# A change to a kernel

A Trainium2 kernel in raw Bass. Each change is traced through the code before it is run; then its result is given, and at the end why.

## The inputs

From the reference program:

~~~python
D_MODEL = 1024
BATCH = 1
SEQ = 256
DEPTH = 2
MLA_HEADS = 4
MLA_NOPE = 128
MLA_ROPE = 64
MLA_V = 128
MLA_Q_RANK = 384
MLA_KV_RANK = 256
ROPE_THETA = 10000.0
DIFF_HEADS = 4
DIFF_QK = 64
DIFF_V = 2 * DIFF_QK
MIX_WIDTH = MLA_HEADS * MLA_V + DIFF_HEADS * DIFF_V
IN_SIZES = (MLA_Q_RANK, MLA_KV_RANK, MLA_ROPE,
            DIFF_HEADS * 2 * DIFF_QK, DIFF_HEADS * 2 * DIFF_QK, DIFF_HEADS * DIFF_V)
IN_COLS = MLA_Q_RANK + MLA_KV_RANK + MLA_ROPE + 3 * DIFF_HEADS * 2 * DIFF_QK
NUM_BUCKETS = 32
MAX_DISTANCE = 128
D_FF_DENSE = 2816
N_EXPERTS = 8
TOP_K = 2
D_FF_EXPERT = 3584
N_DENSE = (DEPTH + 1) // 2
N_MOE = DEPTH // 2
DN_ALPHA = (2 * DEPTH) ** 0.25
DN_BETA = (8 * DEPTH) ** -0.25
BLOCK_Q = 128
PLE_DIM = 256
N_EVEN = (DEPTH + 1) // 2
N_ODD = DEPTH // 2
RG_WIDTH = 512
RG_BLOCKS = 8
RG_BLOCK = RG_WIDTH // RG_BLOCKS
RG_CONV = 4
RG_C = 8.0
ML_HEADS = 4
ML_HEAD_DIM = 128
ML_WIDTH = ML_HEADS * ML_HEAD_DIM
ML_CONV = 4
ML_CHUNK = 64
AT_HEADS = 16
def setup_inputs(seed=0):
    out = dict(first_inputs(seed))
    for name, value in second_inputs(seed + 1).items():
        if name != "x":
            out[name + "_2"] = value
    return out
def setup_inputs(seed=0):
    import zlib
    import numpy as np
    out = dict(_drawn_inputs(seed))
    spreads = {}
    factors = {'mla_q_norm': 8.0,
     'mla_kv_norm': 8.0,
     'diff_lambda': 2.745,
     'diff_norm': 6.262,
     'norm_ple_2': 5.795,
     'rg_b_a_2': 8.0,
     'rg_b_x_2': 8.0,
     'ml_conv_b_2': 7.6,
     'at_q_norm_2': 8.0,
     'at_k_norm_2': 8.0,
     'at_sinks_2': 52.279,
     'ff_conv_b_2': 4.494}
    for name, (base, spread) in spreads.items():
        noise = np.random.default_rng([zlib.crc32(name.encode()), seed]).standard_normal(out[name].shape)
        drawn = base * np.exp(spread * noise) if base else spread * noise
        out[name] = __import__('jax').numpy.asarray(drawn.astype(out[name].dtype))
    for name, factor in factors.items():
        out[name] = (out[name] * factor).astype(out[name].dtype)
    return out
~~~

## The kernel

This version passes the check below. Parts that the changes do not touch are left out, as marked.

~~~python
import math
from contextlib import ExitStack
import numpy as np
import concourse.bass as bass
from concourse import mybir
ALU = mybir.AluOpType
ACT = mybir.ActivationFunctionType
F = mybir.dt.float32
I32 = mybir.dt.int32
FR = mybir.dt.float32r
AX = mybir.AxisListType.X
MUL, ADD, SUB, MAX, MIN = ALU.mult, ALU.add, ALU.subtract, ALU.max, ALU.min
P = 128
# ... lines 14 to 23 left out
CONSTS = [("ident", 128), ("ones", 256), ("tri", 128), ("tril", 128), ("iota", 256), ("bd2", 2), ("rot", 128), ("anti", 128), ("fold", 128),
          ("maskM", 256), ("maskW", 256), ("cos1", 256), ("oh", 384), ("sel4", 512), ("tri8", 64), ("invf", 1),
          ("colw", 32), ("colh", 16), ("colm", 4)]
SMALLS = [("qn0", 3), ("qn1", 3), ("kvn0", 2), ("kvn1", 2), ("dn0", 1), ("dn1", 1),
# ... lines 28 to 30 left out
          ("lam", 4), ("mcw", 32), ("mcb", 8), ("mnorm", 4), ("aqn", 1), ("akn", 1), ("sinks", 16),
# ... lines 32 to 38 left out
def const_array():
# ... lines 40 to 60 left out
    put("rot", r)
# ... lines 62 to 97 left out
    def tick(self, *names):
        self.n += self.step
        self.name(*names)
        return self.sem, self.step
# ... lines 102 to 104 left out
    def of(self, name):
        return self.sem, (self.known.get(name, self.step) if self.draft else self.known[name])
# ... lines 107 to 206 left out
class Side:
    def __init__(self, sig, tag, w, slots):
        self.pe, self.act, self.dve, self.pool = (sig(f"{x}_done{tag}") for x in ("pe", "act", "dve", "pool"))
        self.w_hi, self.w_lo = sig(f"w_hi{tag}"), sig(f"w_lo{tag}")
        self.landed = [sig(f"w_landed{tag}{i}", 16) for i in range(slots)]
        self.w = w
        self.hi_at = self.lo_at = self.dma_at = 0
def program(nc, ctx, d, out, known, draft):
    T, V, A, G, Y = nc.tensor, nc.vector, nc.scalar, nc.gpsimd, nc.sync
    def sb(name, shape, dt=F):
        return ctx.enter_context(nc.sbuf_tensor(name, shape, dt))
    def sig(name, step=1):
        return Sig(ctx.enter_context(nc.semaphore(name)), step, known.setdefault(name, {}), draft)
# ... lines 220 to 234 left out
    CS = sb("CS", [P, 2, 256])
    SC = sb("SC", [P, 1024])
# ... lines 237 to 247 left out
    YHf = YH[:, 0:4, :].rearrange("p a b -> p (a b)")
    YLf = YL[:, 0:4, :].rearrange("p a b -> p (a b)")
    main = Side(sig, "", all_loads(d), NS + NX)
    more = Side(sig, "_again", again_loads(d), NS + NX)
    pe, act, dve, pool = main.pe, main.act, main.dve, main.pool
    un = main.w.un
    x_in = [sig(f"xT_landed{c}", 16) for c in range(4)]
    first_in = [[sig(f"first{m}_landed{c}", 16) for c in range(4)] for m in range(2)]
    distances_in = sig("distances_landed", 16)
    smalls_in, consts_in, pos_in = sig("smalls_landed", 16), sig("consts_landed", 16), sig("pos_landed", 16)
    ln0_in = sig("ln0_landed", 16)
    b_v_in = sig("bv_landed", 16)
    filled, sent, rows_in, rows_out = (sig(f"{x}_landed", 16) for x in ("fill", "sent", "rows_in", "rows_out"))
# ... lines 261 to 266 stand in the diff
        return CT[:, o:o + n]
    def S(name):
        o, n = soff[name]
        return SM[:, o:o + n]
    ident, ones = C("ident"), C("ones")[:, 0:128]
    def ar(o, *shape):
        n = int(np.prod(shape))
        assert o + n <= AREA
        w = AR[:, o:o + n]
        if len(shape) == 2:
            return w.rearrange("p (a b) -> p a b", a=shape[0])
        return w
    def flat(x):
        return x.rearrange("p a b -> p (a b)")
    def heads(x, h):
        return x.rearrange("p (h x) -> p h x", h=h)
    emptied = {b: [] for b in range(8)}
    def bk(b):
        return PSM[:, b, :]
    def pair(i):
        return PSM[:, 2 * i:2 * i + 2, :].rearrange("p a b -> p (a b)")
    def claim_bank(b, but=()):
# ... lines 289 to 293 left out
    def take(b):
        claim_bank(b)
        return bk(b)
# ... lines 297 to 299 left out
    def empties(b, *by):
        emptied[b] = list(by)
# ... lines 302 to 304 left out
    def hold_clock(b, n, first=None, second=None):
        ps, w, x = take(b), ones if first is None else first, C("ones") if second is None else second
# ... lines 307 to 315 left out
    def pe_added(b, n, t, h):
        ps = take(b)
        T.wait_ge(*added_in[n].of("all"))
# ... lines 319 to 326 left out
    def pool_added_load(n, l, t=None):
        q = d[f"pT{l}"].rearrange("(k p) n -> p k n", p=P)
        G.dma_start(ADD_Q[n], q if t is None else q[:, :, t * P:(t + 1) * P]).then_inc(*added_in[n].tick())
        G.dma_start(ADD_P[n], d[f"ple_p{l}"].rearrange("(k p) n -> p k n", p=P)).then_inc(*added_in[n].tick("all"))
    def pool_added_back(l):
        G.wait_ge(*added_out.of("all"))
        G.wait_ge(*dve.of(f"c{l}.h1"))
        G.dma_start(BACK_ROWS, PD[256 * l:256 * l + 256, :].rearrange("(t p) n -> p t n", p=P)).then_inc(*added_back[l].tick("all"))
# ... lines 335 to 357 left out
    def load_to(s, m):
        while s.dma_at < m:
# ... lines 360 to 373 left out
            for n, x in enumerate(src):
# ... lines 375 to 379 left out
    def load_first(m, c):
        src, _, _, q, _, _ = main.w.loads[m]
        Y.dma_start(RAW[:, q, :].rearrange("p (k x) -> p k x", k=8)[:, 2 * c:2 * c + 2, :], src[:, 2 * c:2 * c + 2, :]
                    ).then_inc(*first_in[m][c].tick("all"))
        main.dma_at = m + 1
    def hi_first(m, c):
        raw, hi, _ = first_piece(m, c)
        A.wait_ge(*first_in[m][c].of("all"))
# ... lines 388 to 411 left out
    def gemm_a(ps, s, n, c0, x, kn, xw=None):
# ... lines 413 to 438 left out
        T.matmul(ps, x[0], w[0], start=first, stop=False)
        T.matmul(ps, x[0], w[1], start=False, stop=False)
        return T.matmul(ps, x[1], w[0], start=False, stop=last)
# ... lines 442 to 454 left out
        ps = claim(ab[t])
# ... lines 456 to 516 left out
    def rsqrt2(y, val, x1, hv):
# ... lines 518 to 524 left out
        for _ in range(3):
            for n, c in enumerate(col):
# ... lines 527 to 529 left out
            for n, c in enumerate(col):
# ... lines 531 to 533 left out
    def pe_sums(name, i, groups, two):
        ps, hd = claim(i), 2 if two else 1
        w = len(groups) * hd
        for t in range(2):
            for n, chunks in enumerate(groups):
                for c, sq in enumerate(chunks):
                    x = T.matmul(ps[:, t * w + n * hd:t * w + (n + 1) * hd], sq[:, t * P:(t + 1) * P],
                                 C("bd2") if two else ones[:, 0:1], start=c == 0, stop=c == len(chunks) - 1)
        x.then_inc(*pe.tick(name))
        drained(i, (dve, name))
    def dve_scales(name, i, w, inv_n, eps, at=256):
        ps = pair(i)
        val, r, w1, w2 = (SC[:, o:o + 2 * w] for o in (at, at + 2 * w, at + 4 * w, at + 6 * w))
# ... lines 547 to 549 left out
        elif isinstance(inv_n, list):
            for n, (x, y) in enumerate(zip(inv_n, eps)):
# ... lines 552 to 558 left out
    def scales_at(w, at=256):
        return SC[:, at + 2 * w:at + 4 * w].rearrange("p (t n) -> p t n", t=2)
    COLS = SC[:, 640:896]
    def pe_cols(name, b, n, terms):
        ps = take(b)
        for i, (w, x) in enumerate(terms):
# ... lines 565 to 578 left out
    def spread(ps, r, n, hd):
        m = P // hd
        for t in range(2):
            for h in range(hd):
                x, o = r[:, t, hd * n + h:hd * n + h + 1].to_broadcast([P, m]), ps[h * m:(h + 1) * m, t * P:(t + 1) * P]
# ... lines 584 to 588 left out
    def dve_soft(st, u, L, bias_ap, scale, ps, W, sink=None):
        nm, sm, sk, r = (SC[:, 64 + 16 * (u % 8) + 4 * n:68 + 16 * (u % 8) + 4 * n] for n in range(4))
# ... lines 591 to 598 left out
        V.tensor_reduce(nm, L, AX, MAX, negate=True).then_inc(*dve.tick(f"{st}.m{u}"))
# ... lines 600 to 610 left out
    def act_soft(st, u, L, sink=False):
        nm, sm, sk = (SC[:, 64 + 16 * (u % 8) + 4 * n:68 + 16 * (u % 8) + 4 * n] for n in range(3))
# ... lines 613 to 619 left out
    def norm_tiles(t):
        o = 24 * t
        return SC[:, o:o + 12].rearrange("p (h s) -> p h s", h=2), SC[:, o + 12:o + 14], *(
            SC[:, o + n:o + n + 1] for n in (14, 15, 16, 17)), SC[:, o + 18:o + 20], SC[:, o + 20:o + 21]
# ... lines 624 to 648 left out
        A.activation(half(Z, t, 1), half(Z, t, 1), ACT.Identity, scale=y, bias=nb).then_inc(*act.tick(f"{st}.z{t}1"))
# ... lines 650 to 657 left out
        l, which = n // 2, n % 2 + 1
# ... lines 659 to 666 left out
        A.activation(half(Z, t, h), half(X, t, h), ACT.Square, scale=1.0 / 32, accum_out=ss[:, h:h + 1]
                     ).then_inc(*act.tick(f"{st}.sq{t}"))
    def pe_vector(name, i):
        ps = claim(i)
        for k in range(8):
            x = T.transpose(ps[:, k * P:(k + 1) * P], S(name)[:, k:k + 1].to_broadcast([P, P]), ident)
# ... lines 673 to 679 left out
    def pe_rows(st, Z, banks, t, between=None):
        for b in range(2):
            if b and between is not None:
                between()
            ps = take(banks[t][b])
# ... lines 685 to 700 left out
        A.activation(junk, half(X, t, b), ACT.Square, scale=1.0 / 32, accum_out=ss[:, b:b + 1]).then_inc(*act.tick(f"{st}.ms"))
# ... lines 702 to 746 left out
    def act_ln_turned(st, Z, ab, scale, bias):
# ... lines 748 to 752 left out
        act_vector("nm1", 1, flat(Tz))
# ... lines 754 to 835 left out
    LAM, DNL = SC[:, 200:212], SC[:, 220:221]
    STILL = ar(0, 256)
    def diff_cols(t):
        return (SC[:, 280 + 24 * t + 4 * n:284 + 24 * t + 4 * n] for n in range(5))
    def soft_cols(u):
        return (SC[:, 64 + 16 * u + 4 * n:68 + 16 * u + 4 * n] for n in range(4))
    def mask_m(W):
        return C("maskM")[:, 256 - W:256].unsqueeze(1).to_broadcast([P, 4, W])
    def pe_mixer(l):
        st = f"m{l}"
        U = un[f"{st}.in3"][0]
        def proj(n, b, xw=None):
            ps = take(b)
            for c in range(2):
                chunk(n, c, ps, xw if c == 0 else None)
        def chunk(n, c, ps, xw=None):
            u = un[f"{st}.in{n}"][c]
            gemm_a(ps[:, c * 256:(c + 1) * 256], main, u, 0, XX, 8, xw).then_inc(*pe.tick(("unit", u), f"{st}.in{n}"))
        def logits_diff(t):
            W = P * (t + 1)
            ps = [claim((1, 0)[c]) if t else take(c) for c in range(2)]
# ... lines 857 to 874 left out
        def first(m, b):
# ... lines 876 to 878 left out
            for c in range(4):
# ... lines 880 to 882 left out
                for h, u in enumerate(us):
# ... lines 884 to 893 left out
                if (m, c) == (0, 1):
                    T.wait_ge(*distances_in.of("all"))
                    T.matmul(take(4)[0:4, 0:384], S("relb")[0:32, :], C("oh")[0:32, :], start=True, stop=True
                             ).then_inc(*pe.tick("bias.r4"))
                    empties(4, (dve, "bias.r4"))
        def lam():
            T.wait_ge(*dve.of(f"{st}.lam"))
            T.matmul(take(5)[:, 0:2], C("ones")[0:64, 0:128], LAM[0:64, 0:2], start=True, stop=True).then_inc(*pe.tick(f"{st}.lam"))
# ... lines 902 to 921 left out
        if l == 0:
            T.wait_ge(*consts_in.of("all"))
            T.wait_ge(*smalls_in.of("all"))
# ... lines 925 to 927 left out
            for n in range(2):
                x = T.matmul(ps[:, n * 512:(n + 1) * 512], C("anti"), flat(CC[:, 2 * n:2 * n + 2, :]), start=True, stop=True)
            x.then_inc(*pe.tick("bias.tz"))
            drained(3, (dve, "bias.tz"))
        c4 = take(4)
# ... lines 933 to 940 left out
        c5 = take(5)
# ... lines 942 to 947 left out
        for n in range(2):
            for h, u in enumerate(un[f"{st}.dv{n}"]):
# ... lines 950 to 956 left out
                if (n, h) == (0, 1):
                    T.wait_ge(*act.of(f"{st}.sq2"))
                    pe_cols(f"{st}.ss", 1, 2, [(C("colm")[:, 2 * (c // 3):2 * (c // 3) + 2], SQC[:, c, :]) for c in range(5)])
                if (n, h) == (1, 0):
                    pe_cols_turned(f"{st}.ss", 1, f"{st}.ss")
                    T.wait_ge(*dve.of(f"{st}.E0"))
                    take(0)
# ... lines 964 to 968 left out
        ps = take(1)
        spread(ps[:, 0:256], scales_at(2), 1, 1)
        T.wait_ge(*dve.of(f"{st}.krt"))
        T.matmul(ps[:, 256:512], C("fold"), KRT, start=True, stop=True).then_inc(*pe.tick(f"{st}.sp"))
        empties(1, (act, f"{st}.kr"))
        def up(i, ws):
            ps = claim(i)
            for m, u in enumerate(un[f"{st}.uq{ws}"]):
# ... lines 977 to 990 left out
        def av_diff(t):
            ps = take(2 + t)
# ... lines 993 to 1008 left out
        ps = claim(0)
# ... lines 1010 to 1014 left out
        def turn_diff(t):
            ps = take(2 + t)
# ... lines 1017 to 1023 left out
        ps, w = claim(2), unit(main, uv)
# ... lines 1025 to 1039 left out
        take(6)
# ... lines 1041 to 1046 left out
        def av_mla(t, b):
            ps = take(b)
# ... lines 1049 to 1057 left out
        def turn0():
            take(7)
# ... lines 1060 to 1085 left out
    def act_mixer(l):
# ... lines 1087 to 1095 left out
        def latent(n, b):
# ... lines 1097 to 1101 left out
            for i, c in enumerate(cs):
                sc = S(f"qn{l}")[:, c:c + 1] if c < 3 else S(f"kvn{l}")[:, c - 3:c - 2]
# ... lines 1104 to 1106 left out
        if l:
            copy(flat(DQ[:, 0:2, :]), bk(0), f"{st}.dq0")
# ... lines 1109 to 1112 left out
        if l:
            copy(flat(DQ[:, 2:4, :]), bk(1), f"{st}.dq1")
# ... lines 1115 to 1125 left out
        copy(flat(DK[:, 2:4, :]), bk(3), f"{st}.dk1")
# ... lines 1127 to 1145 left out
        copy(flat(DPT[0]), bk(0), f"{st}.dPT0")
        hi_to(main, U + 22)
        A.wait_ge(*pe.of(f"{st}.dv"))
        copy(flat(DV), pair(1), f"{st}.dV")
# ... lines 1150 to 1154 left out
        copy(flat(DPT[1][:, 2:4, :]), bk(1), f"{st}.dPT1")
        A.wait_ge(*pe.of(f"{st}.uq0"))
        copy(flat(QT), pair(2), f"{st}.qT")
# ... lines 1158 to 1189 left out
        copy(flat(APT[0]), bk(7), f"{st}.aPT0")
# ... lines 1191 to 1196 left out
        copy(flat(APT[1][:, 2:4, :]), bk(1), f"{st}.aPT1")
        hi_to(main, un[f"{st}.o0"][0] + NU)
        values(1, 7)
        if l == 0:
            act_norm_x(f"{st}ln", ar(0, 2, 1024), (0, 3), S(f"g1{l}"), S(f"b1{l}"))
        else:
            act_ln_turned(f"{st}ln", ar(0, 2, 1024), (0, 3), S(f"g1{l}"), S(f"b1{l}"))
    def dve_mixer(l, xr):
        st, U = f"m{l}", un[f"m{l}.in3"][0]
        lam0 = 0.8 - 0.6 * math.exp(-0.3 * l)
        dl = S(f"dl{l}")
# ... lines 1208 to 1229 left out
        def latent(n, b):
            V.wait_ge(*act.of(f"{st}.yh{n}"))
            for i, c in enumerate((2 * n, 2 * n + 1) if n < 2 else (4,)):
                sc = S(f"qn{l}")[:, c:c + 1] if c < 3 else S(f"kvn{l}")[:, c - 3:c - 2]
                V.scalar_tensor_tensor(YL[:, c, :], bk(b)[:, i * 256:(i + 1) * 256], sc, YH[:, c, :].bitcast(F), MUL, SUB
                                       ).then_inc(*dve.tick(f"{st}.y{n}"))
        def lam():
            V.wait_ge(*smalls_in.of("all"))
            V.tensor_tensor(LAM[0:64, 0:1], dl[0:64, 0:1], dl[0:64, 1:2], MUL).then_inc(*dve.tick())
            V.tensor_tensor(LAM[0:64, 1:2], dl[0:64, 2:3], dl[0:64, 3:4], MUL).then_inc(*dve.tick(f"{st}.lam"))
            V.tensor_scalar(DNL, S(f"dn{l}"), 1.0 - lam0, None, MUL).then_inc(*dve.tick(f"{st}.dnl"))
# ... lines 1241 to 1254 left out
        V.tensor_copy(flat(DK[:, 0:2, :]), bk(2)).then_inc(*dve.tick(f"{st}.dk0"))
        lo_to(main, U + 11)
        if l == 0:
            V.wait_ge(*pe.of("bias.tz"))
            V.tensor_tensor(Tz[:, :, :], heads(pair(3), 4), C("maskM").unsqueeze(1).to_broadcast([P, 4, 256]), ADD
# ... lines 1260 to 1278 left out
        V.tensor_tensor(KRT, bk(6)[:, 256:512], C("cos1"), MUL).then_inc(*dve.tick(f"{st}.krt"))
        V.wait_ge(*pe.of(f"{st}.ss"))
        val, r, w1, w2 = (SC[:, o:o + 4] for o in (256, 260, 264, 268))
# ... lines 1282 to 1284 left out
        for n, (x, y) in enumerate(((192.0 / 384, 192e-6), (1.0 / 256, 1e-6))):
# ... lines 1286 to 1290 left out
        V.tensor_copy(flat(DPT[1][:, 0:2, :]), bk(0)).then_inc(*dve.tick(f"{st}.dPT1"))
# ... lines 1292 to 1310 left out
        V.tensor_tensor(QR, heads(pair(3), 4), C("cos1").unsqueeze(1).to_broadcast([P, 4, 256]), MUL).then_inc(*dve.tick(f"{st}.qR"))
        V.wait_ge(*pe.of(f"{st}.uk"))
        V.wait_ge(*act.of(f"{st}.kr"))
        V.tensor_tensor(KT, heads(pair(0), 4), KS.unsqueeze(1).to_broadcast([P, 4, 256]), MUL).then_inc(*dve.tick(f"{st}.kT"))
# ... lines 1315 to 1322 left out
        def normal(t):
# ... lines 1324 to 1327 left out
            V.tensor_tensor(AE[t], AE[t], r.unsqueeze(2).to_broadcast([P, 4, P * (t + 1)]), MUL).then_inc(*dve.tick(f"{st}.aE{t}"))
# ... lines 1329 to 1342 left out
        V.tensor_copy(flat(APT[1][:, 0:2, :]), bk(0)).then_inc(*dve.tick(f"{st}.aPT1"))
# ... lines 1344 to 1346 left out
        norm(f"{st}ln", ar(0, 2, 1024), (0, 3), S(f"g1{l}"), S(f"b1{l}"),
# ... lines 1348 to 1357 left out
    def pe_ffn(st, nj, xw, gu, yp, tail, turn, between={}, late=None):
# ... lines 1359 to 1366 left out
        def down(j):
# ... lines 1368 to 1371 left out
            for c, u in enumerate(un[f"{st}.d{j}"]):
# ... lines 1373 to 1377 left out
        for j in range(nj):
            for n, name in enumerate("gu"):
                claim(gu[n])
                if (j, n) == (0, 0) and st != "f0":
                    for c, u in enumerate(un[f"{st}.g0"]):
                        gemm_w(2 * gu[0] + c, main, u, None if c else xw, range(4))
                for c, u in enumerate(un[f"{st}.{name}{j}"]):
# ... lines 1385 to 1444 left out
    def dve_hidden(st, j, gu):
        h, q, _, hh, hl = ffn_tiles(j)
        V.wait_ge(*act.of(f"{st}.g{j}"))
        if st != "f0":
            V.tensor_tensor(heads(q, 2), heads(q, 2), RB.unsqueeze(1).to_broadcast([P, 2, 256]), MUL).then_inc(*dve.tick())
# ... lines 1450 to 1477 left out
    TV, TR_, TW1, TW2 = (SC[:, 460 + 2 * n:462 + 2 * n] for n in range(4))
    NV, NR, NW1, NW2, NH = (SC[:, 468 + 2 * n:470 + 2 * n] for n in range(5))
    def pe_factor(st):
        T.wait_ge(*dve.of(f"{st}.r"))
        spread(take(0)[:, 0:256], TR_.rearrange("p (t n) -> p t n", t=2), 0, 1).then_inc(*pe.tick(f"{st}.rb"))
# ... lines 1483 to 1516 left out
    def dve_conv(st, l, gu):
        fw, fb = S(f"fcw{l}").rearrange("p (j c) -> p j c", j=3), S(f"fcb{l}")
        def f(j):
# ... lines 1520 to 1529 left out
            V.tensor_tensor(heads(gs, 2), heads(gs, 2), RB.unsqueeze(1).to_broadcast([P, 2, 256]), MUL
# ... lines 1531 to 1544 left out
    NSP, PW1, PW2, PW3 = (SC[:, 976 + 4 * n:980 + 4 * n] for n in range(4))
    HBA, HBX, HMN, HBO, DIF = SC[:, 992:996], SC[:, 996:1000], SC[:, 1000:1004], SC[:, 1004:1008], SC[0:4, 1008:1016]
# ... lines 1547 to 1575 left out
    def dve_params():
        dve_min_abs(PW2, S("lam"))
# ... lines 1578 to 1581 left out
        V.tensor_scalar(PW1, S("lam"), -1.0, 0.0, MUL, MAX).then_inc(*dve.tick())
# ... lines 1583 to 1586 left out
        V.tensor_tensor(GTT, ident, C("iota")[:, 0:128], MUL).then_inc(*dve.tick())
        V.wait_ge(*dve.last())
        V.tensor_reduce(PIX, GTT, AX, ADD).then_inc(*dve.tick("par.pix"))
        V.tensor_scalar(HBA, S("rba"), 0.5, None, MUL).then_inc(*dve.tick())
        V.tensor_scalar(HBX, S("rbx"), 0.5, None, MUL).then_inc(*dve.tick())
        V.tensor_scalar(HMN, S("mnorm"), 0.5, None, MUL).then_inc(*dve.tick())
        V.tensor_scalar(HBO, S("bin")[:, 20:24], 0.5, None, MUL).then_inc(*dve.tick())
        for n in range(2):
            V.tensor_scalar(DIF[:, 4 * n:4 * n + 4], ident[0:4, 0:4], S("bif")[0:4, n:n + 1], None, MUL
                            ).then_inc(*dve.tick("par"))
    def act_trig():
        for n in range(2):
            A.wait_ge(*dve.of(f"trig{n}"))
            A.activation(CS[:, n, :], CS[:, n, :], ACT.Sin).then_inc(*act.tick("trig"))
    def dve_trig():
        V.wait_ge(*pos_in.of("all"))
        V.tensor_copy(AN, POS[:, :]).then_inc(*dve.tick())
        V.wait_ge(*dve.last())
        V.tensor_scalar(AN, AN, C("invf"), None, MUL).then_inc(*dve.tick())
        for n in range(2):
            rr = CS[:, n, :]
# ... lines 1608 to 1632 left out
    RL, RPOS, RMSK, RGATE, RRANK, RS2 = (SC[:, 512 + 16 * n:528 + 16 * n] for n in range(6))
    PIX, GEFF = SC[:, 1016:1017], SC[:, 908:912]
    XS, YS, G0 = flat(XT[:, 0:4, :]), flat(XT[:, 4:8, :]), ar(4608, 1024)
    BACK = [G0, XS, YS, G0]
    T8, GTT, EQ, RSM = SC[:, 608:624], SC[:, 640:768], SC[:, 768:896], SC[:, 896:920]
    LGT = SC[:, 640:896]
    def pe_router():
        ps = take(4)
        for t in range(2):
# ... lines 1642 to 1644 left out
            for k in range(8):
                q = 32 * (k % 4)
                i = T.matmul(ps[q:q + 8, t * P:(t + 1) * P], S("router")[:, k * 8:(k + 1) * 8], XT[:, k, t * P:(t + 1) * P],
# ... lines 1648 to 1655 left out
        ps = take(4)
        T.wait_ge(*dve.of("mo.msk"))
        T.matmul(ps[:, 0:8], C("tri"), RMSK[:, 0:8], start=True, stop=True)
        T.matmul(ps[:, 8:16], C("tri"), RMSK[:, 8:16], start=True, stop=False)
        T.matmul(ps[:, 8:16], ones, RMSK[:, 0:8], start=False, stop=True).then_inc(*pe.tick("mo.pos"))
        ps = take(0)
# ... lines 1662 to 1677 left out
    def dve_router():
        ps = pair(2)
# ... lines 1680 to 1685 left out
        lj, le = rl.unsqueeze(2).to_broadcast([P, 2, 8, 8]), rl.unsqueeze(3).to_broadcast([P, 2, 8, 8])
# ... lines 1687 to 1689 left out
        V.tensor_tensor(e4, e4, C("tri8").rearrange("p (e j) -> p e j", e=8).unsqueeze(1).to_broadcast([P, 2, 8, 8]), MUL
# ... lines 1691 to 1728 left out
    def dve_places():
# ... lines 1730 to 1735 left out
        V.scalar_tensor_tensor(at.rearrange(te, t=2), C("iota")[:, 0:8].unsqueeze(1).to_broadcast([P, 2, 8]), 128.0,
                               RPOS.rearrange(te, t=2), MUL, ADD).then_inc(*dve.tick())
        V.tensor_scalar(spare, C("iota")[:, 0:4], 128.0, 1024.0, MUL, ADD).then_inc(*dve.tick())
# ... lines 1739 to 1759 left out
    def pool_rows():
        for e in range(1, 8):
            G.wait_ge(*dve.of(f"f0.hl{e}"))
            G.dma_start(XD[128 * e:128 * e + 128, :], d["x"][128 * (e % 2):128 * (e % 2) + 128, :]).then_inc(*filled.tick("all"))
    def pool_experts():
        G.wait_ge(*filled.of("all"))
        G.wait_ge(*dve.of("mo.idx"))
        for n in range(4):
            G.indirect_dma_start(out=XD, out_offset=bass.IndirectOffsetOnAxis(ap=IDX[:, n:n + 1], axis=0),
                                 in_=X[:, n % 2, :], in_offset=None).then_inc(*sent.tick("all"))
        G.wait_ge(*act.of("added6.211"))
        G.dma_start(PD[384:512, :], ADDED[2]).then_inc(*added_out.tick("all"))
        G.wait_ge(*sent.of("all"))
# ... lines 1773 to 1779 left out
        G.wait_ge(*added_out.of("all"))
# ... lines 1781 to 1794 left out
    def pe_experts(s):
# ... lines 1796 to 1844 left out
        def product(e, j, m):
            for n in range(2):
                if (j, m) == (0, 0):
                    T.wait_ge(*s.dve.of(f"xe{e}.{n}"))
                for c, u in enumerate(s.w.un[f"{'gu'[m]}{e}.{j}.{n}"]):
# ... lines 1850 to 1855 left out
        def down(e, j, ns=range(2)):
# ... lines 1857 to 1859 left out
            for n in ns:
                for c, u in enumerate(s.w.un[f"d{e}.{j}.{n}"]):
# ... lines 1862 to 1867 left out
        def down_last():
            T.wait_ge(*s.dve.of("hl7.6"))
            units = [u for n in range(2) for u in s.w.un[f"d7.6.{n}"]]
            for h in range(2):
                for c, u in enumerate(units):
# ... lines 1873 to 1977 left out
    def dve_experts(s, o):
        end = s.w.moe_end[1]
        def select(e):
# ... lines 1981 to 1985 left out
            for t in range(2):
                n, io = t * 8 + e, C("iota")[:, o:o + CAP]
# ... lines 1988 to 2099 left out
    N2 = SC[:, 0:48].rearrange("p (t n) -> p t n", t=2)
    NM0, NM0D = flat(XT[:, 0:4, :]), ar(2048, 2, 128)
    def pe_out():
# ... lines 2103 to 2107 left out
        for b in range(2):
            for t in range(2):
                ps = take(4 + 2 * t + b)
# ... lines 2111 to 2183 left out
    GC, EM = SC[:, 540:556], SC[:, 556:572]
    DN, ND, DD = SC[:, 576:584], SC[:, 584:592], SC[:, 592:600]
    def pe_hybrid():
        def proj(i, name, between=(), xw=None):
            ps = claim(i)
            for c, u in enumerate(un[f"hy.{name}0"] + un[f"hy.{name}1"]):
# ... lines 2190 to 2194 left out
        def gate_inputs():
            T.wait_ge(*act.of("nm0.k"))
            wif = S("wif").rearrange("p (k n) -> p k n", k=8)
            T.wait_ge(*dve.of("par"))
            pe_cols("hy.if", 2, 8, [(wif[:, k, :], XT[:, k, :]) for k in range(8)] + [(DIF, C("ones")[0:4, :])])
# ... lines 2200 to 2209 left out
        def rows_turned():
            ps = take(6)
# ... lines 2212 to 2217 left out
        def spread_rows():
            for t, i in ((0, 1), (1, 0)):
                W, ps = P * (t + 1), claim(i)
                for h in range(4):
                    x = T.matmul(ps[:, h * W:(h + 1) * W], C("sel4")[0:4, h * P:(h + 1) * P], R[0][:, 0:W], start=True, stop=True)
# ... lines 2223 to 2232 left out
        def gates():
            for i, name in ((3, "rwa"), (0, "rwx")):
                ps, wv = claim(i), S(name).rearrange("p (c j) -> p c j", c=4)
# ... lines 2236 to 2279 left out
        ps = claim(1)
        for n in range(2):
            for h, u in enumerate(un[f"hy.v{n}"]):
# ... lines 2283 to 2300 left out
    def act_hybrid():
        bn, u0 = S("bin"), un["hy.xr0"][0] + NU
        mw, rw = S("mcw").rearrange("p (j c) -> p j c", j=4), S("rcw").rearrange("p (j c) -> p j c", j=4)
# ... lines 2304 to 2329 left out
        conv(0, "xr", XC, XR, 0, rw, S("rcb"), 0, lambda: act_cols("hy.if", 2, 8))
# ... lines 2331 to 2334 left out
        conv(2, "q", QC, QK, 8, mw, S("mcb"), 0)
# ... lines 2336 to 2348 left out
        A.activation(flat(XC), flat(AA), ACT.Square).then_inc(*act.tick("hy.a2"))
        conv_tanh("q", 0, 1)
        hi_to(main, u0 + 12)
        conv(2, "k", QC, QK, 12, mw, S("mcb"), 4)
# ... lines 2353 to 2360 left out
        A.activation(flat(TR), flat(TR), ACT.Sqrt, scale=-1.0).then_inc(*act.tick("hy.sqrt"))
# ... lines 2362 to 2364 left out
        A.activation(flat(GZ), flat(GR), ACT.Square, scale=math.sqrt(0.044715)).then_inc(*act.tick("hy.g2"))
        hi_to(main, u0 + 18)
        A.wait_ge(*dve.of("hy.gin"))
        A.activation(flat(GZ), flat(GZ), ACT.Tanh, scale=GELU_C).then_inc(*act.tick("hy.gt"))
# ... lines 2369 to 2398 left out
    def dve_hybrid():
        u0 = un["hy.xr0"][0] + NU
        mw, rw = S("mcw").rearrange("p (j c) -> p j c", j=4), S("rcw").rearrange("p (j c) -> p j c", j=4)
# ... lines 2402 to 2415 left out
        def weigh_in(t):
# ... lines 2417 to 2420 left out
            V.tensor_tensor(HL[t][:, :, 0:W], heads(pair(1 - t)[:, 0:4 * W], 4),
                            C("maskM")[:, 256 - W:256].unsqueeze(1).to_broadcast([P, 4, W]), ADD).then_inc(*dve.tick(f"hy.b{t}"))
# ... lines 2423 to 2467 left out
        V.tensor_tensor_scan(R[1], C("ones")[0:4, :], pair(1)[0:4, 256:512], 0.0, MUL, ADD).then_inc(*dve.tick())
# ... lines 2469 to 2471 left out
        V.tensor_tensor_scan(R[2], C("ones")[0:4, :], R[0], -3.0e38, MUL, MAX).then_inc(*dve.tick())
# ... lines 2473 to 2505 left out
        V.wait_ge(*b_v_in.of("all"))
        V.tensor_tensor(HV, pair(1).rearrange("p (t n) -> p t n", t=2), BV[:, :].unsqueeze(1).to_broadcast([P, 2, 512]), ADD
# ... lines 2508 to 2522 left out
        V.wait_ge(*act.of("hy.og"))
        V.tensor_tensor(OO, OO, MT[:, 4:8, :], MUL).then_inc(*dve.tick("hy.om2"))
        lo_to(main, u0 + 24)
        lo_to(main, u0 + 26)
        V.wait_ge(*dve.of("hy.om2"))
        V.wait_ge(*pe.of("hy.sp"))
        V.tensor_tensor(MT[:, 4:8, :], OO, heads(pair(2), 4), MUL).then_inc(*dve.tick("hy.mrg"))
        dve_x("hyo", 2)
        dve_x("hyo", 3)
        lo_to(main, un["hy.o2"][0] + NU)
    RP, QB, SQ, T4, WV = ar(0, 10, 256), ar(2560, 4, 256), ar(3584, 4, 256), ar(4608, 4, 256), ar(6144, 2, 256)
    WE = [ar(6656 + 512 * n, 4, 128) for n in range(4)]
# ... lines 2535 to 2541 stand in the diff
    AV_BANK = [[5, 5], [1, 5]]
    Q_BANKS, RO_BANKS, SS_BANK = {2: (0,), 0: (2, 3), 1: (0, 4)}, {2: (6,), 0: (6, 7), 1: (0, 4)}, {2: 4, 0: 4, 1: 1}
    def win_at(n):
        return slice(8, 10) if n == 2 else slice(4 * n, 4 * n + 4)
    def win_scales(n):
        w = 8 if n == 2 else 16
        return (SC[:, 256 + 64 * n + 16 * i:256 + 64 * n + 16 * i + w] for i in range(4))
    def pe_values(t):
        if t == 0:
            take(1)
        for h, u in enumerate(un["wi.v"]):
            T.wait_ge(*dve.of(f"nm1.x{t}{h}"))
# ... lines 2554 to 2560 left out
    def pe_window():
        def project(n, c, xw=None):
            b = Q_BANKS[n][c // 2]
            if c % 2 == 0:
                take(b)
            u = un["wi.k" if n == 2 else f"wi.q{n}{c // 2}"][c % 2]
            x = gemm_a(bk(b)[:, c % 2 * 256:(c % 2 + 1) * 256], main, u, 0, XX, 8, xw)
            x.then_inc(*pe.tick(("unit", u), f"wi.p{n}{c // 2}"))
            empties(b, (act, f"wi.qb{n}{c // 2}"))
        def sums(n):
            ps, nc = take(SS_BANK[n]), 2 if n == 2 else 4
            T.wait_ge(*act.of(f"wi.sq{n}"))
            for t in range(2):
                for c in range(nc):
                    o = 2 * (nc * t + c)
# ... lines 2576 to 2589 stand in the diff
            T.wait_ge(*dve.of("wi.ss2.r"))
            for c in range(2):
                x = spread(ps[:, c * 256:(c + 1) * 256], r.rearrange("p (t n) -> p t n", t=2), c, 2)
            x.then_inc(*pe.tick("wi.sp"))
            empties(5, (dve, "wi.k"))
        def logits(*us):
            t = us[0] % 2
            W = P * (t + 1)
            for u in us:
                for b in LG_BANKS[u]:
                    take(b)
            T.wait_ge(*dve.of(f"wi.q{us[0] // 4}"))
# ... lines 2602 to 2612 left out
        def turned(u):
            ps = take(PT_BANK[u])
# ... lines 2615 to 2619 left out
        def weigh(g, t):
            b = AV_BANK[g][t]
            ps = take(b)
            T.wait_ge(*act.of("wi.v"))
            us = (4 * g + t, 4 * g + 2 + t)
            for u in us:
                T.wait_ge(*act.of(f"wi.pt{u}"))
            for i, u in enumerate(us):
                x = T.matmul(ps[64 * i:64 * i + 64, :], WV[:, t, (2 * g + i) * 64:(2 * g + i + 1) * 64], flat(WP[u % 4]),
                             start=True, stop=t == 0)
            if t:
                for i, u in enumerate(us):
                    T.wait_ge(*dve.of(f"wi.po{u}"))
                    x = T.matmul(ps[64 * i:64 * i + 64, :], WD[:, (2 * g + i) * 64:(2 * g + i + 1) * 64], flat(WPO[i]),
# ... lines 2634 to 2649 stand in the diff
        logits(1, 3)
        project(1, 1)
        project(1, 2)
# ... lines 2653 to 2659 stand in the diff
        sums(1)
        turned(3)
        weigh(0, 1)
        def turn_first():
            turned(4)
            turned(6)
        def weigh_first():
            weigh(1, 0)
            turned(5)
            turned(7)
        pe_project("wi", (1, 3), lambda kk: XX, lambda kk, t: dve.of(f"wi.x{kk // 4}{t}"),
                   {0: lambda: logits(5), 1: lambda: logits(7), 2: turn_first, 3: weigh_first},
                   lambda t: pe_rows("nf1", ar(0, 2, 1024), NF, t, (lambda: pe_vector("np1", 0)) if t else None), early=True,
                   next_to=lambda: weigh(1, 1))
        drained(1, (dve, "nf1.a01"))
        drained(3, (dve, "nf1.a11"))
    def act_window():
        U = un["wi.v"][0]
# ... lines 2678 to 2686 stand in the diff
            A.activation(SQ[:, 2 * i:2 * i + 2, :], heads(bk(Q_BANKS[n][i]), 2), ACT.Square
                         ).then_inc(*act.tick(f"wi.qb{n}{i}", f"wi.sq{n}"))
        def projected(n, i):
            copied(n, i)
            squared(n, i)
        def soft(u):
            nm, sm, sk, _ = soft_cols(u)
            gr, t = u // 2, u % 2
            L = WE[u % 4]
            _, r, _, _ = win_scales(gr // 2)
            A.wait_ge(*dve.of(f"wi.m{u}"))
            for j in range(4):
# ... lines 2699 to 2702 left out
        def newer(u):
# ... lines 2704 to 2706 left out
            for i, b in enumerate(LG_BANKS[u]):
                A.activation(WE[u % 4][:, 2 * i:2 * i + 2, :], heads(bk(b), 2)[:, :, P:256], ACT.Copy).then_inc(*act.tick(f"wi.lc{u}"))
        def turned(u):
            A.wait_ge(*pe.of(f"wi.T{u}"))
            A.activation(flat(WP[u % 4]), bk(PT_BANK[u]), ACT.Copy).then_inc(*act.tick(f"wi.pt{u}"))
# ... lines 2712 to 2756 left out
        weighed(1, 0)
        hi_to(main, U + 21)
        turned(5)
        turned(7)
        hi_to(main, un["wi.o2"][0] + NU)
        weighed(1, 1)
    def dve_window():
        U = un["wi.v"][0]
        sn = S("sinks")
        def cosines(n, i):
            V.wait_ge(*act.of(f"wi.qc{n}{i}"))
            a = win_at(n).start + 2 * i
# ... lines 2769 to 2779 stand in the diff
        def scales(n):
            val, r, w1, w2 = win_scales(n)
            w = 4 if n == 2 else 8
            V.wait_ge(*pe.of(f"wi.ss{n}"))
            for t in range(2):
                V.tensor_scalar(val[:, w * t:w * t + w], bk(SS_BANK[n])[:, w * t:w * t + w], 1.0 / 64 if n == 2 else 1.0,
                                (RW if n == 2 else RW64)[:, t:t + 1], MUL, ADD).then_inc(*dve.tick(f"wi.ss{n}"))
            rsqrt(r, val, w1, w2)
            dve.name(f"wi.ss{n}.r")
        def masked(u):
            L = WE[u % 4]
            V.wait_ge(*pe.of(f"wi.lg{u}"))
            if u > 3:
                V.wait_ge(*pe.of(f"wi.T{u - 4}"))
            V.tensor_tensor(L, heads(bk(LG_BANKS[u][0]), 4), C("maskW")[:, P:256].unsqueeze(1).to_broadcast([P, 4, P]), ADD
                            ).then_inc(*dve.tick(f"wi.l{u}"))
        def older(u):
            V.wait_ge(*act.of(f"wi.lc{u}"))
            for i, b in enumerate(LG_BANKS[u]):
                V.copy_predicated(WE[u % 4][:, 2 * i:2 * i + 2, :], C("tri").bitcast(I32).unsqueeze(1).to_broadcast([P, 2, P]),
# ... lines 2800 to 2819 left out
        def normal(*us):
            divisors(*us)
            V.wait_ge(*dve.last())
            for u in us:
                _, _, _, r = soft_cols(u)
                V.tensor_tensor(WE[u % 4], WE[u % 4], r.unsqueeze(2).to_broadcast([P, 4, P]), MUL).then_inc(*dve.tick(f"wi.n{u}"))
        def part_older(u):
            V.wait_ge(*act.of(f"wi.pt{u}"))
            V.tensor_tensor(WPO[u // 2 % 2], WP[u % 4], C("tril").unsqueeze(1).to_broadcast([P, 4, P]), MUL
# ... lines 2829 to 2836 left out
                V.wait_ge(*dve.last())
                V.reciprocal(r, sm).then_inc(*dve.tick(f"wi.r{u}"))
        def rows(g, t):
            V.wait_ge(*act.of(f"wi.h{g}{t}"))
            h = XH[:, 4 * g:4 * g + 4, t * P:(t + 1) * P]
            V.tensor_tensor(XL[:, 4 * g:4 * g + 4, t * P:(t + 1) * P], heads(bk(AV_BANK[g][t]), 4), h.bitcast(F), SUB
                            ).then_inc(*dve.tick(f"wi.x{g}{t}"))
        lo_to(main, U + 5)
        dve_rows_scale("nm1", RV, RR, RW1, RW2)
        dve.name("nm1.rr")
        V.tensor_scalar(RW, RV, 1e-6, None, MUL).then_inc(*dve.tick())
        V.tensor_scalar(RW64, RV, 64e-6, None, MUL).then_inc(*dve.tick())
# ... lines 2849 to 2856 stand in the diff
        sines(2)
        lo_to(main, U + 9)
        scales(2)
        V.wait_ge(*act.of("wi.v"))
        V.tensor_tensor(WD, WV[:, 0, :], WV[:, 1, :], SUB).then_inc(*dve.tick("wi.wd"))
        cosines(0, 0)
        lo_to(main, U + 12)
        cosines(0, 1)
        V.wait_ge(*pe.of("wi.sp"))
        V.tensor_tensor(RP[:, 8:10, :], RP[:, 8:10, :], heads(bk(5), 2), MUL).then_inc(*dve.tick("wi.k"))
        sines(0)
        scales(0)
# ... lines 2869 to 2904 left out
    def pe_ple_rows(l, t, b):
        ps = take(NPB[t][b])
# ... lines 2907 to 2955 left out
        A.activation(half(TG, t, h), res(PLE_O[l], t, h), ACT.Tanh, scale=NH[:, t:t + 1]).then_inc(*act.tick(f"{st}.t{t}{h}"))
    def dve_ple(l, t, h):
        st = f"p{l}"
        V.wait_ge(*act.of(f"{st}.t{t}{h}"))
        V.wait_ge(*added_back[l].of("all"))
# ... lines 2961 to 2966 left out
    GAIN = {"nf0": LG[:, 0, :], "np0": LG[:, 1, :], "nf1": flat(XT[:, 0:4, :]), "np1": flat(XT[:, 4:8, :])}
# ... lines 2968 to 2970 left out
    def of(sem, st):
        return lambda t, h: [(sem, f"{st}{t}{h}")]
# ... lines 2973 to 3005 left out
    def scalar_program():
        for c in range(4):
            hi_first(0, c)
            A.wait_ge(*x_in[c].of("all"))
# ... lines 3010 to 3017 left out
        act_norm_x("f0ln", ar(4096, 2, 1024), (0, 3), S("g20"), S("b20"))
# ... lines 3019 to 3051 left out
    def vector_program():
# ... lines 3053 to 3060 left out
        dve_mixer(0, [(res_in, "all")])
        dve_ffn("f0", 11, 2, F0_GU, dve_swiglu)
        dve_norm_x("f0ln", ar(4096, 2, 1024), (0, 3), S("g20"), S("b20"), bank(F0_Y),
# ... lines 3064 to 3069 left out
        for l in range(2):
# ... lines 3071 to 3080 left out
            if l == 0:
                Z = ar(2048, 2, 1024)
                V.wait_ge(*act.of("nm1.v"))
                for t, h in ((0, 0), (0, 1), (1, 0), (1, 1)):
                    dve_ple(0, t, h)
                    V.wait_ge(*dve.last())
                    dve_gain("nm1", Z, t, h, flat(Tz))
# ... lines 3088 to 3098 left out
    def gpsimd_program():
        o, n = coff["oh"]
        r, m = soff["relb"]
        G.wait_ge(*x_in[0].of("all"))
        G.dma_start(CT[0:32, o:o + n], d["consts"][0:32, o:o + n]).then_inc(*distances_in.tick())
        G.dma_start(SM[0:32, r:r + m], d["smalls"][0:32, r:r + m]).then_inc(*distances_in.tick("all"))
# ... lines 3105 to 3120 left out
    def sync_program():
        o, n = coff["oh"]
        r, m = soff["relb"]
        for c in range(4):
            load_first(0, c)
            Y.dma_start(XT[:, 2 * c:2 * c + 2, :], d["xT"][256 * c:256 * c + 256, :].rearrange("(k p) n -> p k n", p=P)
                        ).then_inc(*x_in[c].tick("all"))
# ... lines 3128 to 3130 left out
        Y.dma_start(SM[:, 0:r], d["smalls"][:, 0:r]).then_inc(*smalls_in.tick("all"))
        load_to(main, 5)
        Y.dma_start(CT[:, 0:o], d["consts"][:, 0:o]).then_inc(*consts_in.tick())
        Y.dma_start(CT[:, o + n:cn], d["consts"][:, o + n:cn]).then_inc(*consts_in.tick("all"))
        load_to(main, 8)
        Y.dma_start(X[:, :, :], d["x"].rearrange("(t p) n -> p t n", p=P)).then_inc(*res_in.tick("all"))
# ... lines 3137 to 3140 left out
        Y.dma_start(POS[:, :], d["positions"].partition_broadcast(P)).then_inc(*pos_in.tick("all"))
        Y.dma_start(BV[:, :], d["b_v"].partition_broadcast(P)).then_inc(*b_v_in.tick("all"))
# ... lines 3143 to 3147 left out
        for t in range(2):
            for h in range(2):
                Y.wait_ge(*dve.of(f"p1.X{t}{h}"))
                Y.dma_start(out[t * P:(t + 1) * P, h * 512:(h + 1) * 512], half(X, t, h)).then_inc(*out_done.tick("all"))
        Y.wait_ge(*out_done.of("all"))
# ... lines 3153 to 3168 left out
def _layout(inp):
# ... lines 3170 to 3174 left out
    for l in range(2):
# ... lines 3176 to 3180 left out
        rope = np.concatenate([u[:, :, 128:192], u[:, :, 160:192], u[:, :, 128:160]], 2).reshape(384, 512)
        arr[f"w_uq{l}"] = np.concatenate([nope, rope], 1)
# ... lines 3183 to 3233 left out
    put("aqn", np.concatenate([g["at_q_norm_2"][0]] * 2)[:, None])
    put("akn", np.concatenate([g["at_k_norm_2"][0]] * 2)[:, None])
# ... lines 3236 to 3253 left out
~~~

## The check

Each version is built for the chip and then run in the instruction-level simulator with its race detector on. The run must end, and the outputs must be finite and agree with the reference within bounds. A version can fail by a data race, a semaphore race, a deadlock, NaN or inf, wrong values, a read of memory that it has not written, or a refusal by the build. The simulator fills memory that was never written with NaN and refuses most reads of bytes that still belong to an earlier tile. The race detector takes semaphore waits and drains, with what follows from them, as order. Queue order serves between TensorE's matmuls and transposes, except in the row-tile case below; on another engine it does not order a compute instruction's write after an earlier compute instruction's read, whatever the distance. It also counts as data races, when nothing orders them, two engines on one PSUM bank and 32-partition quadrant, reads included; two matmuls from different row tiles of one tiling mode into one bank and quadrant; and two Pool instructions in which different Q7 cores both read or both write the same 16 partitions, the cores being counted from each operand's start partition. A wait on an engine's compute instruction covers its earlier compute instructions. Most reads of SBUF or PSUM bytes last written under another tensor's name are refused, padding included.

## Change 1, to the kernel above

~~~diff
--- before.py
+++ after.py
@@ -261,6 +261,7 @@
     back_in = [sig(f"back{n}_landed", 16) for n in range(4)]
     added_in = [sig(f"added{n}_landed", 16) for n in range(3)]
     added_out, added_back = sig("added_stored", 16), [sig(f"added_back{l}", 16) for l in range(2)]
+    rotated = {(n, i): sig(f"rotated{n}{i}", 16) for n in range(3) for i in range(1 if n == 2 else 2)}
     res_in, ln_in, tz_in, out_done = sig("x_landed", 16), sig("ln_landed", 16), sig("tz_landed", 16), sig("out_landed", 16)
     def C(name):
         o, n = coff[name]
@@ -2535,7 +2536,7 @@
     WP, WPO = [ar(9728 + 512 * n, 4, 128) for n in range(4)], [ar(11776 + 512 * n, 4, 128) for n in range(2)]
     WD = ar(8704, 256)
     NSK = SC[:, 960:976]
-    ROT = [SC[:, 640:768], SC[:, 768:896]]
+    ROT_GAIN = SC[:, 640:642]
     RV, RR, RW1, RW2, RW, RW64 = (SC[:, 448 + 2 * n:450 + 2 * n] for n in range(6))
     LG_BANKS = [(5,), (2, 3), (1,), (6, 7), (0,), (1, 5), (4,), (0, 4)]
     PT_BANK = [5, 6, 1, 7, 1, 0, 5, 4]
@@ -2576,14 +2577,12 @@
                     x = T.matmul(ps[:, o:o + 2], SQ[:, c, t * P:(t + 1) * P], C("bd2"), start=True, stop=True)
             x.then_inc(*pe.tick(f"wi.ss{n}"))
             empties(SS_BANK[n], (dve, f"wi.ss{n}"))
-        def rope(n):
-            for i, b in enumerate(RO_BANKS[n]):
-                take(b)
-                T.wait_ge(*act.of(f"wi.qc{n}{i}"))
-                T.wait_ge(*dve.of("wi.rot"))
-                T.matmul(bk(b), ROT[n == 2], flat(QB[:, 2 * i:2 * i + 2, :]), start=True, stop=True
-                         ).then_inc(*pe.tick(f"wi.ro{n}"))
-                empties(b, (dve, f"wi.ro{n}"))
+        def rotated_gains():
+            ps = take(6)
+            for i, n in enumerate(("aqn", "akn")):
+                x = T.matmul(ps[:, i:i + 1], C("rot"), S(n), start=True, stop=True)
+            x.then_inc(*pe.tick("wi.rot"))
+            empties(6, (dve, "wi.rot"))
         def spread_keys():
             ps = take(5)
             _, r, _, _ = win_scales(2)
@@ -2634,16 +2633,15 @@
                                  start=False, stop=True)
             x.then_inc(*pe.tick(f"wi.av{g}{t}"))
             empties(b, (dve, f"wi.x{g}{t}"))
+        rotated_gains()
         project(2, 0, by_blocks("nm1"))
         project(2, 1)
         project(0, 0)
-        rope(2)
         project(0, 1)
         sums(2)
         project(0, 2)
         project(0, 3)
         spread_keys()
-        rope(0)
         sums(0)
         project(1, 0)
         logits(0, 2)
@@ -2653,7 +2651,6 @@
         project(1, 3)
         turned(0)
         turned(2)
-        rope(1)
         weigh(0, 0)
         turned(1)
         logits(4, 6)
@@ -2678,9 +2675,14 @@
         def copied(n, i):
             A.wait_ge(*pe.of(f"wi.p{n}{i}"))
             if n != 2:
-                A.wait_ge(*pe.of(f"wi.ro{0 if n else 2}"))
+                A.wait_ge(*rotated[0 if n else 2, 0].of("all"))
                 A.wait_ge(*dve.of(f"wi.c0{i}" if n else "wi.c20"))
+                A.wait_ge(*dve.of(f"wi.q{0 if n else 2}"))
             A.activation(QB[:, 2 * i:2 * i + 2, :], heads(bk(Q_BANKS[n][i]), 2), ACT.Copy).then_inc(*act.tick(f"wi.qc{n}{i}"))
+            A.wait_ge(*act.of(f"wi.qc{n}{i}"))
+            for a in range(4):
+                A.dma_start(T4[32 * a:32 * a + 32, 2 * i:2 * i + 2, :], QB[32 * (a ^ 1):32 * (a ^ 1) + 32, 2 * i:2 * i + 2, :]
+                            ).then_inc(*rotated[n, i].tick("all"))
         def squared(n, i):
             if n != 2:
                 A.wait_ge(*pe.of(f"wi.ss{0 if n else 2}"))
@@ -2769,11 +2771,11 @@
             V.scalar_tensor_tensor(RP[:, a:a + 2, :], QB[:, 2 * i:2 * i + 2, :], S("akn") if n == 2 else S("aqn"),
                                    CS[:, 0, :].unsqueeze(1).to_broadcast([P, 2, 256]), MUL, MUL).then_inc(*dve.tick(f"wi.c{n}{i}"))
         def sines(n):
-            V.wait_ge(*pe.of(f"wi.ro{n}"))
             m = 2 * len(RO_BANKS[n])
-            for i, b in enumerate(RO_BANKS[n]):
-                V.tensor_tensor(T4[:, 2 * i:2 * i + 2, :], heads(bk(b), 2), CS[:, 1, :].unsqueeze(1).to_broadcast([P, 2, 256]), MUL
-                                ).then_inc(*dve.tick(f"wi.ro{n}"))
+            for i in range(len(RO_BANKS[n])):
+                V.wait_ge(*rotated[n, i].of("all"))
+                V.scalar_tensor_tensor(T4[:, 2 * i:2 * i + 2, :], T4[:, 2 * i:2 * i + 2, :], ROT_GAIN[:, (n == 2):(n == 2) + 1],
+                                       CS[:, 1, :].unsqueeze(1).to_broadcast([P, 2, 256]), MUL, MUL).then_inc(*dve.tick(f"wi.ro{n}"))
             V.wait_ge(*dve.last())
             q = RP[:, win_at(n), :]
             V.tensor_tensor(q, q, T4[:, 0:m, :], ADD).then_inc(*dve.tick(f"wi.q{n}"))
@@ -2849,8 +2851,8 @@
         for a in range(2):
             V.tensor_scalar(NSK.rearrange("p (g a b) -> p g a b", g=4, a=2)[:, :, a, :],
                             sn.rearrange("p (g b a) -> p g b a", g=4, b=2)[:, :, :, a], -1.0, None, MUL).then_inc(*dve.tick("wi.nsk"))
-        V.tensor_scalar(ROT[0], C("rot"), S("aqn"), None, MUL).then_inc(*dve.tick())
-        V.tensor_scalar(ROT[1], C("rot"), S("akn"), None, MUL).then_inc(*dve.tick("wi.rot"))
+        V.wait_ge(*pe.of("wi.rot"))
+        V.tensor_copy(ROT_GAIN, bk(6)[:, 0:2]).then_inc(*dve.tick("wi.rot"))
         lo_to(main, U + 7)
         cosines(2, 0)
         lo_to(main, U + 8)
~~~

### Trace

1. The diff, hunk by hunk.
   - Five 16-step semaphores `rotated[n, i]` are added, for (0,0), (0,1), (1,0), (1,1) and (2,0).
   - `ROT` (SC columns 640:896) becomes `ROT_GAIN`, SC 640:642.
   - `rope(n)` (banks 6; 6,7; 0,4) goes. `rotated_gains()` arrives, with two matmuls into columns 0 and 1 of bank 6.
   - `rotated_gains()` is called first in `pe_window`; the three `rope` calls go.
   - `copied(n, i)` trades its wait on `wi.ro` for `rotated` and `wi.q`, and issues four DMAs QB -> T4 from the ACT queue.
   - `sines(n)` waits on `rotated` and scales T4 in place in SBUF, reading `ROT_GAIN`.
   - The two DVE writes of ROT become a wait on `pe.of("wi.rot")` and one copy of bank 6 columns 0:2.

2. Arithmetic. The old product was `ROT.T @ QB`: row j got rot[p,j]·gain[p]·QB[p], with p the partner of j. The new gain column is `C("rot").T @ gain`, rot[p,j]·gain[p] at row j. T4 rows 32a come from QB rows 32(a^1): blocks 0,1,2,3 take 1,0,3,2. That is the half swap of a 64-wide head, two heads per 128 partitions. Lines 40 to 60, which build `rot`, are left out; a signed half swap fits the 64-row heads. `(n == 2):(n == 2) + 1` gives 0:1 for aqn and 1:2 for akn, matching the enumeration order. The values agree.

3. `rotated_gains`. Do two `start=True` matmuls in one bank spoil each other? The Trainium skill's PSUM page says that the first matmul of a group clears bits over the bank and not data; neither column accumulates further. Column 0 survives. The operands are [128,128] and [128,1], loaded long before. `take(6)` claims the bank, `empties(6, (dve, "wi.rot"))` names the DVE reader, and DVE waits for `pe.of("wi.rot")` before the copy. The next claim of bank 6, in `logits(1, 3)`, waits for that copy. No bank conflict.

4. Banks left by `rope`. Bank 0 goes from the keys (emptied by `wi.qb20`) to `project(1,0)`, and after `wi.qb10` to `logits(4, 6)`. Bank 4 goes from the sums to `project(1,2)` and then to logits after `wi.qb11`. Each claim has a named emptier, and `squared` follows `copied` on ACT. Closed.

5. DMA counts. Each `rotated[n, i]` gets four ticks of 16, a = 0..3, and "all" ends at 64. Only the full 64 is waited for, so sharing one semaphore among four DMAs does no harm. Before them stands `A.wait_ge(*act.of(f"wi.qc{n}{i}"))`, so QB is written before it is read.

6. Overwrites of QB and T4. For n = 0, `copied` waits for `rotated[2,0]`, `c20` and `wi.q2`: the n = 2 DMA has read QB, and DVE has read both QB and T4. For n = 1, i = 1, the wait names only `rotated[0,0]`, while QB chunks 2:4 were read under `rotated[0,1]`. Does that leave a gap? `wi.q0` comes after `sines(0)`, which waits for `rotated[0,1]`. Closed. T4's earlier owners in AR (columns 4608:5632) include G0. DVE's use of it precedes the `nm1` values that `project(2, ...)` consumes, and `copied` waits for that projection. The visible lines order it.

7. Can the new `wi.q` waits cycle? `copied(1, ·)` waits for `wi.p1i`, already behind `logits(0, 2)`, which needs `wi.q0`; nothing new there. `copied(0, 0)` waits for `wi.q2`, which needs `lo_to(main, U + 8)` on DVE and hence ACT's conversion of those units. The ACT lines 2712 to 2756 are left out, so that placement cannot be checked. No cycle appears in the printed lines.

8. `ROT_GAIN`: who orders its read? The write is `V.tensor_copy(ROT_GAIN, bk(6)[:, 0:2])`, ticking `dve` as `wi.rot`. The first reader is `V.scalar_tensor_tensor(...)` in `sines(2)`, also on DVE. In between come `lo_to(U + 7)`, `cosines(2, 0)` and `lo_to(U + 8)`. Formerly `rope` held `T.wait_ge(*dve.of("wi.rot"))`, and DVE then waited for PE. The hunk removes both, and the reader is now DVE itself.

9. Does any remaining wait lead back to that copy?
   - `sines(2)` waits for `rotated[2,0]`, from ACT DMAs behind `wi.qc20`, and that behind `pe.of("wi.p20")`.
   - `wi.p20` is the end of `project(2, 1)`. PE waits there for the `nm1` values and the `wi.k` weights.
   - With U at `wi.v`, two units there and two in `wi.k`, the keys are probably U+2 and U+3. Their low parts are made by the end of `lo_to(main, U + 5)`, which DVE runs before the gain copy.
   - For n = 2, `copied` has no wait on `dve`. `cosines` waits only for `act.of("wi.qc20")`.
   - PE's own wait for `dve` `wi.rot` is the claim of bank 6 in `logits(1, 3)`, much later.

   So `rotated[2,0]` can be reached without any wait that follows the copy.

10. Could `lo_to` supply the order? Its body is left out. By its role it needs landed data, ACT's high parts and freed slots from older units, none of which needs an instruction after `wi.rot`. `V.wait_ge(*dve.last())` in `sines` comes after the `scalar_tensor_tensor`, too late for its operand. `RW`, read in `scales(2)`, stands behind that wait and is covered.

11. Does queue order serve? The check grants it to TensorE and otherwise counts waits and drains. The Trainium skill's VectorE page says that the per-op DRAIN does not make a same-engine read after a write safe, and names a `[P,1]` per-partition scalar read stale. It also says that one intervening DVE op removes the effect on silicon, and several ops intervene here, so the values would probably be right. The detector goes by recorded order, and none is printed. The passing code likewise puts `V.wait_ge(*dve.of("hy.om2"))` after two `lo_to` calls before reading its own result.

12. Weighing. Arithmetic, bank handover and the T4/QB reuse close. A cycle through `wi.q2` is only possible, on left-out lines. The fault that the printed lines support is the unordered DVE write and read of SC 640:642, first in `sines(2)`. The forecast is a data race; the doubt lies in the body of `lo_to` and in how the detector treats a distant read after a write on one engine.

Verdict before the run: it fails with a data race (chance of passing: 37 in 100).

### Result

The version failed with a data race.

~~~text
RaceCondition: Single-core race (core 0)
READ(SC) without proper synchronization with prior op WRITE(SC) which is DVE instruction #1924, but this READ is only synchronized with DVE instructions through #1918.
Prior Instruction I-23708 : DVE TensorCopy wait:S[pe_done]>=1121 out=[dt.float32@SC_set+640:[[1024, 128], [1, 2]]] in=[dt.float32@psum_set+3072:[[4096, 128], [1, 2]]]  update:S[dve_done]++1
Current Instruction I-23718 : DVE TensorScalarPtr wait:S[rotated20]>=64 out=[dt.float32@arena_set+4608:[[14336, 128], [1, 512]]] in=[dt.float32@arena_set+4608:[[14336, 128], [1, 512]], dt.float32@SC_set+641:[[1024, 128], [1, 1]], dt.float32@CS_set+256:[[512, 128], [0, 2], [1, 256]]] op0=AluOpType.mult reverse0=False op1=AluOpType.mult reverse1=False apply_transpose=False is_tensor_scalar_addr=False is_scalar_tensor_tensor=True is_tensor_tensor_scan=False negate_second_output=False  update:S[dve_done]++1
~~~

## Trying a fix

Steps 8 and 9 found it: DVE #1924 writes SC 640:642 (`ROT_GAIN`), and the `sines(2)` read at SC+641 waits only for `rotated20` and is synchronized with DVE only through #1918. `sines` must wait for `wi.rot` before its loop, which covers every gain read.

~~~diff
--- before.py
+++ after.py
@@ -2772,4 +2772,5 @@
                                    CS[:, 0, :].unsqueeze(1).to_broadcast([P, 2, 256]), MUL, MUL).then_inc(*dve.tick(f"wi.c{n}{i}"))
         def sines(n):
+            V.wait_ge(*dve.of("wi.rot"))
             m = 2 * len(RO_BANKS[n])
             for i in range(len(RO_BANKS[n])):
~~~

The wait names the completion of the copy itself and stands before all readers of `ROT_GAIN`. The copy is earlier in the DVE program, so no cycle arises and no count moves. The remaining risk is a second fault behind the first: a DMA write of T4 against an older owner of those AR columns, or the `wi.q` waits of `copied` against left-out ACT lines. The printed lines close both, so a pass is likelier. Chance of passing: 77 in 100.

The patched version passed the check.

The run confirms that the wait on `wi.rot` orders the copy before its reads, and that the check finds no second fault behind it; the patched version was not run on a chip. It cures the fault. It gives up only DVE's freedom to enter `sines(2)` before the copy completes; in later calls the wait adds nothing. "The printed lines close both" is false: step 7 left the `wi.q` waits open on unprinted lines, and the uses of `G0`, which holds T4's columns earlier, are left out too.

## Why change 1 failed

The rule, from the check's statement, is that on an engine other than TensorE order comes from waits and drains, not from queue position. Before the change PE read the rotation matrices behind `T.wait_ge(*dve.of("wi.rot"))`, and `sines` waited for PE.

On a chip, the VectorE page forbids trusting the DRAIN for a same-engine read after write, but it measured that one intervening DVE op removes the stale read. The printed code puts one DVE op, that of `cosines(2, 0)`, between the copy and the read, which makes harm unlikely; this was not run.

The trace in hindsight. The forecast was right, by the real cause. Steps 8 to 10 decided it, and they hold. The result settles the doubt over `lo_to`: whatever it waits for, it did not cover the copy. It also settles how the detector treats a distant same-engine read after write. The pass of the patched version settles step 7's possible cycle through `wi.q2`, for the build and simulator. Step 9's placing of the key units at U+2 and U+3 was a guess, step 10 rested on the unprinted body of `lo_to`, and step 2 on the unprinted building of `rot`. Step 6's "The visible lines order it" is false: the uses of `G0` are not printed, and the pass settles that order only for the check. Step 11's "several ops intervene here" also rests on the body of `lo_to`; one op is printed.

To carry over. When a change moves a reader onto the engine that writes its operand, TensorE aside, and deletes the other engine's wait in between, check that a wait or drain at or before the reader covers the write's completion.
